# A change to a kernel

A Trainium2 kernel in raw Bass. Each change is traced through the code before it is run; then its result is given, and at the end why.

## The inputs

From the reference program:

~~~python
D_MODEL = 1024
BATCH = 1
SEQ = 256
DEPTH = 4
N_MIXERS = 3
HEAD_DIM = 64
RMS_EPS = 1e-6
NSA_HEADS = 16
NSA_GROUPS = 4
NSA_REP = NSA_HEADS // NSA_GROUPS
NSA_KV = NSA_GROUPS * HEAD_DIM
CMP_BLOCK = 32
CMP_STRIDE = 16
CMP_HIDDEN = 256
SLC_BLOCK = 64
SLC_TOPK = 16
WINDOW = 512
WIN_QBLOCK = 128
NSA_Q_CHUNK = 64
NSA_IN = NSA_HEADS * HEAD_DIM + 6 * NSA_KV + 3 * NSA_HEADS
NSA_SPLITS = [NSA_HEADS * HEAD_DIM + i * NSA_KV for i in range(7)]
MOBA_HEADS = 16
MOBA_BLOCK = 256
MOBA_TOPK = 3
MOBA_Q_CHUNK = 32
CONV_WIDTH = 3
D_FF = -(-8 * D_MODEL // (3 * 256)) * 256
DEPTH_2 = 2
GRID_W = 64
CTX_LEN = 256
Q_BLOCK = 128
ROPE_THETA = 10000.0
LN_EPS = 1e-5
D_FF_2 = 4 * D_MODEL
MLA_HEADS = 8
MLA_Q_RANK = 512
MLA_KV_RANK = 256
MLA_NOPE = 128
MLA_ROPE = 64
MLA_V = 128
NA_HEADS = 16
NA_HEAD_DIM = D_MODEL // NA_HEADS
NA_WIN_ROWS = 8
NA_WIN_COLS = 16
GQA_HEAD_DIM = 128
GQA_Q_HEADS = D_MODEL // GQA_HEAD_DIM
GQA_KV_HEADS = GQA_Q_HEADS // 4
def setup_inputs(seed=0):
    out = dict(first_inputs(seed))
    for name, value in second_inputs(seed + 1).items():
        if name != "x":
            out[name + "_2"] = value
    return out
def setup_inputs(seed=0):
    import zlib
    import numpy as np
    out = dict(_drawn_inputs(seed))
    spreads = {}
    factors = {'norm_final': 3.011,
     'nsa_cmp_pos_k': 6.396,
     'mla_q_norm_2': 8.0,
     'mla_kv_norm_2': 8.0,
     'na_b_qkv_2': 8.0,
     'na_rpb_2': 8.0}
    for name, (base, spread) in spreads.items():
        noise = np.random.default_rng([zlib.crc32(name.encode()), seed]).standard_normal(out[name].shape)
        drawn = base * np.exp(spread * noise) if base else spread * noise
        out[name] = __import__('jax').numpy.asarray(drawn.astype(out[name].dtype))
    for name, factor in factors.items():
        out[name] = (out[name] * factor).astype(out[name].dtype)
    return out
~~~

## The kernel

This version passes the check below. Parts that the changes do not touch are left out, as marked.

~~~python
from contextlib import ExitStack
import concourse.bass as bass
from concourse import mybir
from concourse.alu_op_type import AluOpType as ALU
import numpy as np
ACT = mybir.ActivationFunctionType
F32 = mybir.dt.float32
F32R = mybir.dt.float32r
AX_X = mybir.AxisListType.X
P = 128
D = 1024
S = 256
KD = D // P
# ... lines 14 to 32 left out
LAT = slice(S, 2 * S)
# ... lines 34 to 78 left out
GATE_UNITS = [n for n, (stage, j) in enumerate((stage, j) for stage, _ in PROGRAM for j in range(len(WIDTHS[stage])))
              if stage == "nsa" and j == 13]
HALF_FREED = [n for n, (stage, j) in enumerate((stage, j) for stage, _ in PROGRAM for j in range(len(WIDTHS[stage])))
# ... lines 82 to 84 left out
SMALL = {}
_at = 0
for _name, _width in [
    ("norm_mix", 4 * KD), ("rms_eps", 1), ("ident", P), ("ones", P), ("norm_ffn", 4 * KD), ("norm_final", KD), ("ada_b", MOD_TILES),
    ("ln1_g", 2 * KD), ("ln1_b", 2 * KD), ("ln2_g", 2 * KD), ("ln2_b", 2 * KD), ("q_norm", QR), ("kv_norm", KR),
    ("na_bq", KD), ("na_bk", KD), ("conv_w", 3 * KD), ("pos", 2 * 2 * CMP_BLOCK // 2), ("ln_eps", 1),
    ("zero", 1), ("valid", 2), ("cmp_mask", 2 * CS), ("causal", 2 * P),
    ("cos", S), ("sin", S),
]:
# ... lines 94 to 100 stand in the diff
    return "AD"[j % 2] if quarter < 3 else None
FIRST_SMALL = slice(0, SMALL["ones"].stop)
REST_SMALL = slice(SMALL["ones"].stop, N_SMALL)
class Counts:
    def __init__(self):
        self.n = {"unit": 0, "ada": 0, "A": 0, "D": 0, "E": 0, "mid": 0, "hid": 0, "relu": 0, "res": 0}
    def next(self, name):
        self.n[name] += 1
        return self.n[name] - 1
# ... lines 110 to 115 left out
def program(nc, weights, small, x_t, c_rows, ctx_t, na_bias, na_bv, out_t):
    with ExitStack() as ctx:
        def sem(name):
            return ctx.enter_context(nc.semaphore(name))
        def sb(name, shape, dt=F32):
            return ctx.enter_context(nc.sbuf_tensor(name, shape, dt))
# ... lines 122 to 125 left out
        X = sb("X", [P, KD, 2 * S])
# ... lines 127 to 157 left out
        r_row = sb("r_row", [P, S])
# ... lines 159 to 171 left out
        ps = ctx.enter_context(nc.psum_tensor("ps", [P, 8, 512], F32))
# ... lines 173 to 182 left out
        MEAN, TOK, SPREAD = 4, 5, 6
# ... lines 184 to 187 left out
        warm = sem("warm")
        small_loaded, rest_loaded, x_loaded = sem("small_loaded"), sem("rest_loaded"), [sem("x_loaded0"), sem("x_loaded1")]
        landed = [[sem(f"landed{i}_{h}") for h in range(2)] for i in range(SLOTS)]
        hi_split, lo_split = sem("hi_split"), sem("lo_split")
        unit_done, quarter_high = sem("unit_done"), sem("quarter_high")
        half_free = sem("half_free")
        mid_ready = sem("mid_ready")
        taken = {r: sem(f"taken_{r}") for r in "ADE"}
        c_loaded, c_late_loaded, ada_landed = sem("c_loaded"), sem("c_late_loaded"), [sem("ada_landed0"), sem("ada_landed1")]
        ada_sum, c_late_ready = sem("ada_sum"), sem("c_late_ready")
        res_sq, res_acc, sum_done = sem("res_sq"), sem("res_acc"), sem("sum_done")
        std_ready = sem("std_ready")
        ln = {e: sem(f"ln_{e}") for e in ("pair", "shift", "squared", "added", "summed", "mean", "totals", "var", "std",
                                          "recip", "spread")}
        recip_ready, spread_done = sem("recip_ready"), sem("spread_done")
        centered, x_norm = sem("centered"), sem("x_norm")
        normed, norm_hi, operand = sem("normed"), sem("norm_hi"), sem("operand")
        hid_f, hid_h, hid_ready = sem("hid_f"), sem("hid_h"), sem("hid_ready")
        low_copied, gate_scaled, silu_done = sem("low_copied"), sem("gate_scaled"), sem("silu_done")
        dve_step, act_step = sem("dve_step"), sem("act_step")
        att = {n: {e: sem(f"{n}_{e}") for e in ("s_ready", "s_taken", "exp_done", "p_ready", "t_ready",
                                                "t_taken", "pv_done", "o_hi", "o_ready")}
               for n in ("nsa0", "nsa1", "moba0", "mla0", "na0")}
        nsa_once = {e: sem(e) for e in ("gelu_t", "gates_t", "gates", "cmp_scores", "cmp_added", "cmp_shifted", "cmp_exp", "cmp_p", "cmp_t",
                                     "blocks_hi", "blocks_ready", "gelu_raw", "gelu", "gelu_ready")}
        nsa = [{e: sem(f"{e}{j}") for e in ("shifted", "blocks", "cmp_t_taken")} | nsa_once
               for j in range(2)]
        conv_hi, conv_ready = sem("conv_hi"), sem("conv_ready")
        ctx_loaded, rope_ready, mods_ready = sem("ctx_loaded"), sem("rope_ready"), sem("mods_ready")
        low = {e: sem(f"low_{e}") for e in ("squared", "totals", "std", "recip", "spread")}
        low_high = {e: sem(f"low_high_{e}") for e in ("q", "k", "pe")}
        low_split = {e: sem(f"low_split_{e}") for e in ("q", "k", "pe")}
        na_high = {e: sem(f"na_high_{e}") for e in "qk"}
# ... lines 221 to 226 stand in the diff
            if n > 0:
                eng.wait_ge(s, n)
        def raw(u, c):
            return w_raw[:, u % SLOTS, c]
        gate_at = 2 * GROUPS * CS * 2 + 2 * 2 * GROUPS * P
        gate_both = hid_lo[:, gate_at:gate_at + KD * 6 * HEADS].rearrange("p (k x c) -> p k x c", x=2, c=3 * HEADS)
        def split_parts(u, j):
            c = halves(UNIT_WIDTHS[u])[j]
            if u in GATE_UNITS and j == 1:
                return gate_both[:, :, 0, :], gate_both[:, :, 1, :], raw(u, c).rearrange("p (k c) -> p k c", c=3 * HEADS)
            return w_hi[:, u % SLOTS, c], w_lo[:, u % SLOTS, c], raw(u, c)
        def unit(cnt, rings, banks=None):
            u, made = cnt.next("unit"), []
            for j, ring in enumerate(rings):
# ... lines 241 to 255 left out
        def tail(cnt):
            units, made = [cnt.next("unit") for _ in range(2)], []
            for c in (CTX, LAT):
                for i, ring in enumerate("DA"):
# ... lines 260 to 373 left out
        c_act = [X[:, KD // 2 * j:KD // 2 * (j + 1), CTX] for j in range(2)]
# ... lines 375 to 382 left out
        LOW_RANK = (QR, KR)
# ... lines 384 to 387 left out
        mean_row = p_ring[:, 2, LAT]
# ... lines 389 to 401 left out
        block = ctx.enter_context(nc.Block())
        @block.sync
        def _(sp):
            def load(at):
                kind, n = STREAM[at]
                width = STREAM_WIDTHS[at]
                src = weights[:, at * UC:at * UC + width]
                if kind == "ada":
                    wait(sp, ada_sum, 4 + 2 * (n - 1))
                    if n == ADA_EARLY:
                        sp.wait_ge(att["mla0"]["o_ready"], MLA_H)
                    if n == MOD_LAST:
                        sp.wait_ge(att["na0"]["s_taken"], len(ITEMS["na0"]))
                    sp.dma_start(ada_w[:, n % 2, 0:width], src).then_inc(ada_landed[n % 2], 16)
                else:
                    for h, c in enumerate(halves(width)):
                        if h == 0 and n - SLOTS in HALF_FREED:
                            sp.wait_ge(half_free, HALF_FREED.index(n - SLOTS) + 1)
                        else:
                            wait(sp, unit_done, n - SLOTS + 1)
                        sp.dma_start(raw(n, c), src[:, c]).then_inc(landed[n % SLOTS][h], 16)
            load(0)
            x_rows = x_t.rearrange("(k p) t -> p k t", p=P)
            for h in range(2):
                tiles = slice(KD // 2 * h, KD // 2 * (h + 1))
                sp.dma_start(X[:, tiles, LAT], x_rows[:, tiles]).then_inc(x_loaded[h], 16)
            for at in range(1, len(STREAM)):
                load(at)
            out = out_t.rearrange("(k p) t -> p k t", p=P)
            for h in range(4):
                tiles = slice(2 * h, 2 * h + 2)
                sp.wait_ge(x_final, min(tiles.stop, END_SHARED))
                wait(sp, x_shared, tiles.stop - END_SHARED)
                sp.dma_start(out[:, tiles, :], X[:, tiles, LAT]).then_inc(stored, 16)
            sp.wait_ge(stored, 64)
        @block.tensor
        def _(pe):
            cnt = Counts()
            n = dict(tile=0, hid=0, ln=0, chain=0, squares=0, res=0, recip=0, unit=None, fresh=None)
# ... lines 441 to 454 left out
            def wide_lows(out, slot, tile, xs, stop=False):
                for k, x in enumerate(xs):
# ... lines 457 to 460 left out
            def wide_highs(out, slot, tile, xs, start, stop):
                for k, x in enumerate(xs):
# ... lines 463 to 471 left out
            def fm(out, slot, tile, xs, start=True, stop=True, tile_at=None):
                for k, x in enumerate(xs):
# ... lines 474 to 477 left out
            def tm(out, slot, cols, xs):
                for k, (xh, xl) in enumerate(xs):
# ... lines 480 to 491 left out
            def fm_unit(rings, xs, tile_at=None, each=False, between=None):
# ... lines 493 to 495 left out
                if (each or n["fresh"] is not None) and len(rings) == 2:
                    for j in range(2):
                        start_product(rings[j], made[j][1])
                    for k, x in enumerate(xs):
                        tile_at(k)
                        for j, (bank, p, (ready, _)) in enumerate(made):
# ... lines 502 to 507 left out
                for j, (bank, p, (ready, _)) in enumerate(made):
# ... lines 509 to 565 left out
            def out_units(src, tile_ready, between=None, begun=0, many=4, first="D"):
                for i in range(begun, many):
                    fm_unit(2 * ("D" if i else first), src, None if i else lambda k: pe.wait_ge(tile_ready, k + 1), i == 0,
                            between if i == 1 else None)
# ... lines 570 to 572 left out
            def layer_mean(c, bank):
                pe.wait_ge(ln["summed"], n["chain"])
                mm(ps[:, bank, 0:c.stop - c.start], ones, ln_sum[:, c], True, True).then_inc(ln["mean"], 1)
            def layer_totals(c, tok_bank, many):
                pe.wait_ge(ln["summed"], n["chain"])
# ... lines 578 to 587 left out
            def layer_spread(first, many, bank, at):
                pe.wait_ge(ln["recip"], n["chain"])
# ... lines 590 to 592 left out
                last.then_inc(ln["spread"], 1)
            def layer_sums(T):
                n["ln"] += 1
                n["chain"] += 1
                layer_totals(slice(0, T), TOK, KD)
                layer_mean(slice(0, T), MEAN)
                layer_spread(0, T // P, SPREAD, 0)
            def stream_mean(s_):
                n["chain"] += 1
# ... lines 602 to 617 left out
                        last = fm_tile(ps[:, q["bank"], 0:S], q["u"] % SLOTS, q["m"] * KD + k, xs[k], k == 0, k == KD - 1)
# ... lines 619 to 765 left out
            def run_nsa(j):
# ... lines 767 to 867 left out
                def value_piece(tt, piece, between=None):
# ... lines 869 to 875 left out
                    for k in range(many * piece, many * (piece + 1)):
# ... lines 877 to 879 left out
                        for t, (x, w) in enumerate([(xh, w_hi), (xl, w_hi), (xh, w_lo)]):
# ... lines 881 to 917 left out
            def run_moba(_):
# ... lines 919 to 934 left out
                def value_part(u, h, tt, p):
                    begin(u)
                    bank, many = BANK["A"] + p % 2, KD // 2
                    for k, (xh, xl) in enumerate(raw_tokens(tt)[many * h:many * (h + 1)]):
# ... lines 939 to 951 left out
                def lower_values():
                    u, made = unit(cnt, "AA")
                    for tt, (_, p, (ready, _)) in enumerate(made):
# ... lines 955 to 985 left out
                def out(tiles):
                    for k in tiles:
                        pe.wait_ge(m["o_ready"], k + 1)
                        for j, (bank, _, (ready, _)) in enumerate(out_made):
# ... lines 990 to 1009 left out
            def gate_up(j, xs):
                u, made = unit(cnt, "AD", pair_banks(j))
                begin(u)
                if j == 0:
                    for k, x in enumerate(xs):
                        operand_at(k)
                        for m, (bank, _, _) in enumerate(made if k < KD - 1 else ()):
# ... lines 1017 to 1019 left out
                    for m, (bank, p, (ready, _)) in enumerate(made):
# ... lines 1021 to 1025 left out
                for m, (bank, _, _) in enumerate(made):
                    wide_highs(ps[:, bank, :], u % SLOTS, m * KD, xs, True, False)
                for m, (bank, _, (ready, _)) in enumerate(made):
# ... lines 1029 to 1069 left out
            def by_stream(rings, hooks):
                units = [unit(cnt, r) for r in rings]
                for c in (CTX, LAT):
# ... lines 1073 to 1075 left out
                    for i, (u, made) in enumerate(units):
# ... lines 1077 to 1097 left out
            def low_spread(i):
# ... lines 1099 to 1101 left out
                last.then_inc(low["spread"], 1)
# ... lines 1103 to 1137 left out
            def run_mlp(i):
# ... lines 1139 to 1144 left out
                def plain_up():
# ... lines 1146 to 1149 left out
                    def arrives(k):
# ... lines 1151 to 1153 left out
                        if k == 5:
                            stay_busy(2)
                            n["ln"] += 1
                            n["chain"] += 1
                            layer_totals(slice(0, S), TOK, KD)
                            layer_mean(slice(0, S), MEAN)
                    def spreads(k):
                        if k == 2:
                            layer_spread(0, S // P, SPREAD, 0)
# ... lines 1163 to 1209 left out
                out_units(a, None, lambda: shift_mean(S), begun=1)
            pe.wait_ge(warm, 1)
            keep_warm(4)
            pe.wait_ge(small_loaded, 16)
            keep_warm(2)
            pe.wait_ge(hi_split, 2)
            keep_warm(1)
            pe.wait_ge(lo_split, 1)
            keep_warm(1)
# ... lines 1219 to 1224 stand in the diff
            n = dict(std=0, sum=0, tile=0, normed=0, ln=0, chain=0, squares=0, norm=0, low=0, step=0)
            def step(ins):
                ins.then_inc(act_step, 1)
                n["step"] += 1
            def split(u):
                for h in range(2):
                    wait(act, landed[u % SLOTS][h], 16 * (u // SLOTS + 1))
                    high, _, whole = split_parts(u, h)
                    nc.scalar.copy(high, whole).then_inc(hi_split, 1)
            def landed_half(u, j):
                wait(act, landed[u % SLOTS][j], 16 * (u // SLOTS + 1))
            def split_half(u, j):
                wait(act, landed[u % SLOTS][j], 16 * (u // SLOTS + 1))
                c = halves(UNIT_WIDTHS[u])[j]
                nc.scalar.copy(w_hi[:, u % SLOTS, c], raw(u, c)).then_inc(hi_split, 1)
# ... lines 1240 to 1244 left out
            def drain(dst, made, rows=slice(0, P), func=None, ring="A", **kw):
# ... lines 1246 to 1250 left out
                nc.scalar.activation(dst, src, func or ACT.Copy, **kw).then_inc(taken[ring], 1)
            def high_tile(dst, src):
# ... lines 1253 to 1255 left out
                nc.scalar.copy(dst, src).then_inc(norm_hi, 1)
            def raw_tile(k, gain):
                r = cnt.next("res")
                if gain is not None:
                    n["tile"] += 1
                    nc.scalar.activation(a_hi[:, k, CTX], X[:, k, LAT], ACT.Copy, scale=gain[:, k:k + 1]).then_inc(norm_hi, 1)
                wait(act, res_acc, r - 1)
                nc.scalar.activation(t_ring[:, r % 2, 0:S], X[:, k, LAT], ACT.Square).then_inc(res_sq, 1)
            def residual_tile(made, k, gain, ring="D"):
# ... lines 1265 to 1269 left out
            def residual_deviation():
                n["sum"] += 1
                act.wait_ge(sum_done, n["sum"])
                nc.scalar.activation(stat[:, 0:S // P], ps[:, STAT, 0:S // P], ACT.Sqrt, bias=col("rms_eps"), scale=1.0 / D
# ... lines 1274 to 1284 left out
            def layer_units(cols, T, layer, then=None, first="D"):
                n["ln"] += 1
                n["chain"] += 1
# ... lines 1288 to 1290 left out
                for i in range(4):
# ... lines 1292 to 1296 left out
                    for k in [[], [0, 1, 2, 3], [4, 5], [6, 7]][i]:
                        if k < 4:
                            act.wait_ge(centered, c0 + k + 1)
                        else:
                            act.wait_ge(taken["D"], made[k % 2][1] + 1)
                        wait(act, ln["added"], r0 + k - 1)
                        nc.scalar.activation(t_ring[:, k % 2, 0:T], X[:, k, cols], ACT.Square).then_inc(ln["squared"], 1)
                        if then:
                            if k == 0:
                                nc.scalar.copy(plain_hi[:, :, S:S + 1], mod_g[:, :, 0:1])
                                nc.scalar.copy(plain_hi[:, :, S + 1:PLAIN], mod_b[:, :, 0:1])
                            nc.scalar.activation(plain_hi[:, k, 0:S], X[:, k, cols], ACT.Copy, scale=mod_g[:, k, 0:1]
# ... lines 1309 to 1314 stand in the diff
                if then:
                    act.wait_ge(ln["mean"], n["chain"])
                    nc.scalar.activation(mean_row, ps[:, MEAN, 0:T], ACT.Copy, scale=-1.0 / D).then_inc(rows_ready, 1)
# ... lines 1318 to 1326 stand in the diff
                                             scale=col("ln2_g", layer * KD + k)).then_inc(x_final, 1)
            def stream_layer(ring="D"):
                n["ln"] += 1
                r0 = n["squares"]
                n["squares"] += KD + 4
                c0 = 4 * (n["ln"] - 1)
                def square(i, k, c):
                    wait(act, ln["added"], r0 + i - 1)
                    nc.scalar.activation(t_ring[:, i % 2, c], X[:, k, c], ACT.Square).then_inc(ln["squared"], 1)
# ... lines 1336 to 1338 left out
                def deviation(s_):
                    n["chain"] += 1
                    act.wait_ge(ln["var"], n["chain"])
                    nc.scalar.activation(ln_stat[:, 1, 2 * s_:2 * s_ + 2], ln_stat[:, 0, 2 * s_:2 * s_ + 2], ACT.Sqrt, bias=col("ln_eps")
                                         ).then_inc(ln["std"], 1)
                def modulated(k, c, side):
                    n["norm"] += 1
                    act.wait_ge(x_norm, n["norm"])
                    wait(act, operand, n["tile"] - 1)
                    t = turn_slot[k % 2]
                    nc.scalar.activation(t, X[:, k, c], ACT.Identity, bias=mod_b[:, k, side:side + 1], scale=mod_g[:, k, side:side + 1]
# ... lines 1350 to 1360 left out
                for i, q in enumerate(made[0:4]):
# ... lines 1362 to 1365 left out
                for k in range(KD):
                    if k == KD - 1:
                        landed_half(units[1] + 2, 0)
                        nc.scalar.copy(w_hi[:, (units[1] + 2) % SLOTS, first], raw(units[1] + 2, first)).then_inc(quarter_high, 1)
                    modulated(k, CTX, 1)
                nc.scalar.copy(w_hi[:, (units[1] + 2) % SLOTS, second], raw(units[1] + 2, second)).then_inc(hi_split, 1)
                split_half(units[1] + 2, 1)
                for i, q in enumerate(made[4:8]):
# ... lines 1374 to 1379 left out
            def attention(name, last_value):
                a, items = att[name], ITEMS[name]
                N = len(items) // 2
                for i in range(N + 2):
                    for x in range(2 * i, 2 * i + 2):
                        if i < N:
                            act.wait_ge(a["s_taken"], x + 1)
                            for r, (c, _) in enumerate(items[x]["rows"]):
                                last = nc.scalar.activation(p_slot[x % 4][:, c], p_slot[x % 4][:, c], ACT.Exp,
                                                            bias=negmax[:, x % 4, r:r + 1], scale=-1.0,
# ... lines 1390 to 1393 left out
                    for x in range(2 * i - 4, 2 * i - 2):
                        if 0 <= x and items[x]["last"]:
                            act.wait_ge(a["pv_done"], x + 1)
                            t = items[x]["tile"]
                            nc.scalar.copy(a_hi[:, t, :], ps[:, MLA_O[t % 2], :]).then_inc(a["o_hi"], 1)
                    b = i - 1
                    if 0 <= b < N:
# ... lines 1401 to 1403 left out
                        nc.scalar.copy(t_ring[:, 0:2, :].rearrange("p e (n r c) -> p r (e n) c", r=2, c=HD), turned).then_inc(a["t_taken"], 1)
            def pair_exps(name, i):
                act.wait_ge(att[name]["s_taken"], i + 1)
                rows, W = ITEMS[name][i]["rows"], WIDTH[name]
                for e in range(2):
                    for r, (c, _) in enumerate(rows):
                        at = p_pair(name, i)[:, e * W + c.start:e * W + c.stop]
                        x = len(rows) * e + r
                        last = nc.scalar.activation(at, at, ACT.Exp, bias=negmax[:, i % 4, x:x + 1], scale=-1.0,
                                                    accum_out=sums[:, i % 4, x:x + 1])
                last.then_inc(att[name]["exp_done"], 1)
            def pair_copy(name, b, banks):
# ... lines 1416 to 1419 left out
                nc.scalar.copy(t_pair(name, b).rearrange("p (n r c) -> p r n c", r=2, c=HD), turned).then_inc(att[name]["t_taken"], 1)
            def pair_high(name, b, banks):
                act.wait_ge(att[name]["pv_done"], b + 1)
                t = ITEMS[name][b]["tile"]
                nc.scalar.copy(a_hi[:, t, LAT], ps[:, banks[t % 2], 0:S]).then_inc(att[name]["o_hi"], 1)
# ... lines 1425 to 1446 left out
            def run_nsa(j):
# ... lines 1448 to 1471 left out
                def blocks_high(kv):
                    act.wait_ge(s["blocks"], kv + 3)
                    nc.scalar.copy(blk_hi[:, 16 * kv:16 * kv + 16, :], blk_n[:, 16 * kv:16 * kv + 16, :]).then_inc(s["blocks_hi"], 1)
                def sums_out(kv, u):
                    act.wait_ge(unit_done, u + 1)
                    nc.scalar.copy(gel_raw[:, kv * CMP_HIDDEN:(kv + 1) * CMP_HIDDEN], ps[:, CMP_SUM[kv], 0:CMP_HIDDEN]
# ... lines 1478 to 1498 left out
                for e in range(2):
                    for pair in range(2):
                        g = 2 * pair + e
                        ins = nc.scalar.copy(k_cmp[half(e), pair, e * CS:(e + 1) * CS], ps[half(e), bank, g * CS:(g + 1) * CS])
# ... lines 1503 to 1505 left out
                nc.scalar.copy(gates_t, ps[0:6 * HEADS, bank, 0:S]).then_inc(taken["A"], 1)
                ahead(u)
                act.wait_ge(s["gates_t"], j + 1)
                for tt in range(2):
                    ins = nc.scalar.activation(gate[:, tt, :], ps[:, GATE_BANK, tt * 3 * HEADS:(tt + 1) * 3 * HEADS], ACT.Sigmoid,
                                               scale=stat[:, tt:tt + 1])
# ... lines 1512 to 1518 left out
                def window_values(tt):
                    bank, p, (ready, count) = made[tt]
                    wait(act, ready, count)
                    nc.scalar.activation(v_sb[:, tt, KV:2 * KV], ps[:, bank, 0:KV], ACT.Copy, scale=stat[:, tt:tt + 1]
                                         ).then_inc(taken["D"], 1)
                def beside(i):
                    if i == 0:
                        act.wait_ge(s["cmp_shifted"], j + 1)
                        nc.scalar.activation(cmp_s, cmp_s, ACT.Exp, scale=HD ** -0.5).then_inc(s["cmp_exp"], 1)
                    if i == 1:
                        window_values(0)
                def behind(i):
                    if i == 1:
                        window_values(1)
                        act.wait_ge(s["cmp_t"], j + 1)
                        for b in range(2):
                            nc.scalar.copy(v_sb[:, 2, b * 512:(b + 1) * 512], ps[:, PAIR_T[b], :]).then_inc(s["cmp_t_taken"], 1)
# ... lines 1536 to 1539 left out
            def run_moba(_):
                def exps(i):
                    pair_exps("moba0", i)
                def copy(i):
                    pair_copy("moba0", i, MOBA_T)
                def high(i):
                    pair_high("moba0", i, MOBA_O)
                def evict(made, tt, unit_col):
                    bank, p, (ready, count) = made[tt]
                    wait(act, ready, count)
                    nc.scalar.activation(v_sb[:, tt, unit_col:unit_col + 2 * KV], ps[:, bank, :], ACT.Copy, scale=stat[:, tt:tt + 1]
# ... lines 1551 to 1553 left out
                for i in range(6):
                    if i > 0:
                        copy(i - 1)
                    exps(i)
                    skip("AA")
                copy(5)
# ... lines 1560 to 1565 left out
                copy(6)
# ... lines 1567 to 1577 left out
                copy(7)
# ... lines 1579 to 1584 left out
            def run_conv(_):
                skip("AD", KD)
                for i in range(4):
                    u, made = next_unit("DD")
                    for k in (2 * i, 2 * i + 1):
                        act.wait_ge(taken["D"], made[k % 2][1] + 1)
                        nc.scalar.copy(by_hi[:, k, :], conv_out[:, k, :]).then_inc(conv_hi, 1)
                    ahead(u)
                mixer_ends(col("norm_ffn", 2 * KD, KD), "A")
            def run_ffn(i):
# ... lines 1595 to 1598 left out
                def gate_up(j):
# ... lines 1600 to 1605 left out
                    nc.scalar.copy(low_slot, ps[:, at, S:2 * S]).then_inc(low_copied, 1)
# ... lines 1607 to 1611 left out
                    nc.scalar.copy(hid_hi[:, (h - h0) * S:(h - h0 + 1) * S], t_ring[:, h % 2, 0:S]).then_inc(hid_h, 1)
# ... lines 1613 to 1616 left out
                def down(k):
# ... lines 1618 to 1625 left out
                    nc.scalar.copy(down_low, ps[:, bank, S:2 * S]).then_inc(low_copied, 1)
# ... lines 1627 to 1638 left out
                def context_tile(k):
# ... lines 1640 to 1643 left out
                    nc.scalar.activation(norm_slot[k % 2], ctx_raw[:, k, :], ACT.Identity, bias=mods(0, 0, k, 1), scale=mods(0, 1, k, 1)
# ... lines 1645 to 1652 left out
            def run_enter(_):
                split(cnt.n["unit"] + 2)
                for k in range(KD):
                    n["norm"] += 1
                    act.wait_ge(x_norm, n["norm"])
                    wait(act, operand, n["tile"] - 1)
                    nc.scalar.activation(norm_slot[k % 2], X[:, k, LAT], ACT.Identity, bias=mods(0, 0, k, 0), scale=mods(0, 1, k, 0)
                                         ).then_inc(normed, 1)
                    high_tile(a_hi[:, k, LAT], norm_slot[k % 2])
            def run_mla(_):
# ... lines 1663 to 1665 left out
                def low_tiles(made, ring, dst, gain):
                    for m in range(2):
# ... lines 1668 to 1670 left out
                        nc.scalar.activation(dst[:, m, :], ps[:, bank, :], ACT.Copy, scale=gain[:, m:m + 1]).then_inc(norm_hi, 1)
# ... lines 1672 to 1677 left out
                def low_deviation(i):
                    act.wait_ge(low["totals"], i + 1)
                    nc.scalar.activation(low_stat[:, i, :], ps[:, LOW_TOK, 4 * i:4 * i + 4], ACT.Sqrt, bias=col("rms_eps"),
                                         scale=1.0 / (P * LOW_RANK[i])).then_inc(low["std"], 1)
# ... lines 1682 to 1685 left out
                low_tiles(made, "D", cq_hi[:, 2:4, :], col("q_norm", 2, 2))
# ... lines 1687 to 1694 left out
                for i in range(2):
                    u, made = next_unit("AAAA")
                    for m in range(4):
                        act.wait_ge(taken["A"], made[m][1] + 1)
                        nc.scalar.copy(a_hi[:, 4 * i + m, :], q_sb[:, 4 * i + m, :]).then_inc(low_high["q"], 1)
# ... lines 1700 to 1704 left out
                for h in range(MLA_H):
                    act.wait_ge(taken["A"], made[h][1] + 1)
                    nc.scalar.copy(k_hi[:, h, :], k_sb[:, h, :]).then_inc(low_high["k"], 1)
                vu, made = next_unit("D" * 8)
                def value(i):
# ... lines 1710 to 1712 left out
                    nc.scalar.activation(v_sb[:, tt, 512 * c:512 * c + 512], ps[:, bank, :], ACT.Copy, scale=low_stat[:, 1, tt:tt + 1]
                                         ).then_inc(taken["D"], 1)
                for i in range(7):
                    value(i)
                    if i <= QR:
                        act.wait_ge(rope_ready, QR + 1)
                        nc.scalar.copy(pe_hi[i], pe_sb[:, i, :]).then_inc(low_high["pe"], 1)
# ... lines 1720 to 1725 left out
            def run_mlp(i):
# ... lines 1727 to 1739 left out
                def plain_up(j):
                    u, _ = next_unit(PLAIN_RINGS[j])
                    ahead(u)
                    for m in range(2):
# ... lines 1744 to 1753 left out
                        nc.scalar.copy(last_hi[k], y).then_inc(hid_h, 1)
                def modulated(k):
                    n["norm"] += 1
                    act.wait_ge(x_norm, n["norm"])
                    wait(act, operand, n["tile"] - 1)
                    t = plain_out[k % 2]
                    nc.scalar.activation(t, X[:, k, LAT], ACT.Identity, bias=mod_b[:, k, 0:1], scale=mod_g[:, k, 0:1]).then_inc(normed, 1)
# ... lines 1761 to 1782 left out
            def run_na(_):
# ... lines 1784 to 1799 left out
                for i in range(4):
                    u, made = next_unit("AA")
                    for m in range(2):
# ... lines 1803 to 1805 left out
                        scaled_q = dict(scale=HD ** -0.5, bias=col("na_bq", k))
# ... lines 1807 to 1827 left out
        @block.vector
        def _(dve):
            cnt = Counts()
            n = dict(std=0, spread=0, tile=0, ln=0, ln_stream=0, chain=0, squares=0, step=0, norm=0, low=0, low_part=0)
            v = nc.vector
            def step(ins):
                ins.then_inc(dve_step, 1)
                n["step"] += 1
            def sync():
                dve.wait_ge(dve_step, n["step"])
# ... lines 1838 to 1871 left out
            def residual_deviation(inverted=False):
                if not inverted:
                    residual_reciprocal()
                n["spread"] += 1
                dve.wait_ge(spread_done, n["spread"])
            def norm_row(inverted=False):
                residual_deviation(inverted)
                step(v.tensor_copy(r_row[:, :], ps[:, STAT, 0:S]))
                sync()
            def raw_low(k, gain):
# ... lines 1882 to 1885 left out
                v.scalar_tensor_tensor(a_lo[:, k, CTX], X[:, k, LAT], gain[:, k:k + 1], a_hi[:, k, CTX].bitcast(F32),
                                       ALU.mult, ALU.subtract).then_inc(operand, 1)
            def scaled(made, dst, ring="A"):
                bank = ready(made)
                return v.tensor_tensor(dst, ps[:, bank, 0:S], r_row[:, :], ALU.mult).then_inc(taken[ring], 1)
# ... lines 1891 to 1905 left out
            def layer_scales(gname, bname, layer, next_layer, chunk):
                g, b = col(gname, layer * KD, KD), col(bname, layer * KD, KD)
                j = (next_layer * ADA_CHUNKS + chunk) * KD
                shift, scale = mod[:, j:j + KD, :], mod[:, j + KD:j + 2 * KD, :]
                step(v.tensor_tensor(mod_g[:, :, :], scale, g.unsqueeze(2).to_broadcast([P, KD, 2]), ALU.mult))
                step(v.tensor_tensor(mod_b[:, :, :], scale, b.unsqueeze(2).to_broadcast([P, KD, 2]), ALU.mult))
# ... lines 1912 to 1915 left out
            def scale_residual(k, cols):
                step(v.tensor_scalar(X[:, k, cols], X[:, k, cols], alpha_g[:, k:k + 1], alpha_b[:, k:k + 1], ALU.mult, ALU.add))
# ... lines 1918 to 1927 left out
            def layer_begins(res, cols, T, r0, first="D", split_ahead=True):
                total = ln_sum[:, 0:T]
                def residual(k, m, ring="D"):
                    bank = ready(m)
                    for c, s_ in HALVES if cols == ALL else [(LAT, 0)]:
                        src = ps[:, bank, c] if cols == ALL else ps[:, bank, 0:S]
                        last = v.scalar_tensor_tensor(X[:, k, c], src, mods(*res, k, s_), X[:, k, c], ALU.mult, ALU.add)
                    last.then_inc(taken[ring], 1)
                def shifted(k):
                    return v.scalar_tensor_tensor(X[:, k, cols], ps[:, STAT, 0:T], -1.0 / (2 * P), X[:, k, cols], ALU.mult, ALU.add)
# ... lines 1938 to 1941 left out
                v.tensor_tensor(total, X[:, 0, cols], X[:, 1, cols], ALU.add).then_inc(ln["pair"], 1)
# ... lines 1943 to 1955 left out
                step(v.tensor_tensor(total, X[:, 2, cols], X[:, 3, cols], ALU.add))
# ... lines 1957 to 1961 left out
            def layer_variance(tokens, bank):
                n["chain"] += 1
                many = tokens.stop - tokens.start
                mean, second = ln_stat[:, 1, tokens], ln_stat[:, 0, tokens]
                dve.wait_ge(ln["totals"], n["chain"])
                step(v.tensor_scalar(mean, ps[:, bank, 0:many], 1.0 / D, None, ALU.mult))
                sync()
                step(v.tensor_tensor(mean, mean, mean, ALU.mult))
                sync()
                v.scalar_tensor_tensor(second, ps[:, bank, 4:4 + many], 1.0 / D, mean, ALU.mult, ALU.subtract).then_inc(ln["var"], 1)
                dve.wait_ge(ln["mean"], n["chain"])
            def layer_recip(tokens):
                dve.wait_ge(ln["std"], n["chain"])
                v.reciprocal(ln_stat[:, 2, tokens], ln_stat[:, 1, tokens]).then_inc(ln["recip"], 1)
            def layer_units(res, cols, T, then=None, first="D"):
# ... lines 1977 to 1982 left out
                def plain_low(k):
# ... lines 1984 to 1987 left out
                    v.scalar_tensor_tensor(plain_lo[:, k, 0:S], X[:, k, cols], mod_g[:, k, 0:1], plain_hi[:, k, 0:S].bitcast(F32),
                                           ALU.mult, ALU.subtract).then_inc(plain_ready, 1)
                for i in range(2, 4):
# ... lines 1991 to 2001 left out
                    for m in range(2):
# ... lines 2003 to 2006 left out
                        ins = v.tensor_tensor(total, total, X[:, k + m, cols], ALU.add)
# ... lines 2008 to 2015 left out
                    if i < 3:
                        ahead(u)
                    if then:
                        for q in (2, 3) if i == 2 else (6, 7):
                            plain_low(q)
                tokens = slice(0, T // P)
                if then:
                    ahead(u)
                    layer_variance(tokens, TOK)
                    layer_recip(tokens)
                    return
                def center(k):
                    return v.scalar_tensor_tensor(X[:, k, cols], ps[:, MEAN, 0:T], -1.0 / D, X[:, k, cols], ALU.mult, ALU.add)
                layer_variance(tokens, TOK)
                step(center(0))
                step(center(1))
                layer_recip(tokens)
                for k in range(2, 6):
# ... lines 2034 to 2048 stand in the diff
                wait(dve, hi_split, 2 * u + j + 1)
                c = halves(UNIT_WIDTHS[u])[j]
                minus(w_lo[:, u % SLOTS, c], raw(u, c), w_hi[:, u % SLOTS, c]).then_inc(lo_split, 1)
            def stream_layer(res, ring="D"):
                sync()
                n["ln"] += 1
                r0 = n["squares"]
                n["squares"] += KD + 4
                _, shifted = layer_begins(res, ALL, 2 * S, r0, ring)
# ... lines 2058 to 2062 left out
                def arrives(q):
                    wait(dve, *q["ready"])
                    x = X[:, q["k"], q["c"]]
                    v.scalar_tensor_tensor(x, ps[:, q["bank"], 0:S], mods(*res, q["k"], int(q["c"] == CTX)), x, ALU.mult, ALU.add
                                           ).then_inc(taken[q["ring"]], 1)
                def counted(i, q):
# ... lines 2069 to 2071 left out
                    ins = v.tensor_tensor(total, total, X[:, q["k"], q["c"]], ALU.add)
# ... lines 2073 to 2077 left out
                def center(k, s_):
                    x = X[:, k, (CTX, LAT)[s_]]
                    step(v.scalar_tensor_tensor(x, ps[:, STREAM_BANKS[s_][0], 0:S], -1.0 / D, x, ALU.mult, ALU.add))
                def normalized(k, s_):
                    x = X[:, k, (CTX, LAT)[s_]]
                    n["norm"] += 1
                    v.tensor_tensor(x, x, ps[:, STREAM_BANKS[s_][2], S:2 * S], ALU.mult).then_inc(x_norm, 1)
# ... lines 2085 to 2089 left out
                def stream(s_, beside):
                    tokens = slice(2 * s_, 2 * s_ + 2)
                    dve.wait_ge(ln["mean"], n["chain"] + 1)
                    center(0, s_)
                    center(1, s_)
                    layer_variance(tokens, STREAM_BANKS[s_][1])
                    center(2, s_)
                    center(3, s_)
                    layer_recip(tokens)
                    beside(-1)
                    for k in range(4, KD):
                        center(k, s_)
                    dve.wait_ge(ln["spread"], n["chain"])
# ... lines 2103 to 2109 left out
                for i, q in enumerate(made[0:4]):
# ... lines 2111 to 2141 left out
            def mixer_ends(gain, first="D"):
                step(v.memset(sq_sum, 0.0))
                sync()
                for i in range(4):
                    ring = first if i == 0 else "D"
                    u, made = next_unit(2 * ring)
                    for m in range(2):
                        bank = ready(made[m])
                        k = 2 * i + m
                        v.tensor_tensor(X[:, k, LAT], ps[:, bank, 0:S], X[:, k, LAT], ALU.add).then_inc(taken[ring], 1)
# ... lines 2152 to 2155 left out
            def pair_reduce(name, i, banks, bias=False):
# ... lines 2157 to 2161 left out
                for e in range(2):
# ... lines 2163 to 2165 left out
                    for r, (c, mask) in enumerate(rows):
# ... lines 2167 to 2171 left out
            def pair_normalize(name, b):
# ... lines 2173 to 2183 left out
                for e in range(2):
                    for r, (c, _) in enumerate(rows):
# ... lines 2186 to 2209 left out
            def attention(name):
# ... lines 2211 to 2213 left out
                for i in range(N + 2):
                    if i < N:
# ... lines 2216 to 2218 left out
                        for x in range(2 * i, 2 * i + 2):
                            for r, (c, mask) in enumerate(items[x]["rows"]):
# ... lines 2221 to 2223 left out
                        for x in range(2 * i, 2 * i + 2):
# ... lines 2225 to 2228 left out
                            for r, (c, _) in enumerate(items[x]["rows"]):
# ... lines 2230 to 2465 left out
                    v.tensor_tensor(conv_z[:, k, :], ps[:, bank, 0:S], c, ALU.mult).then_inc(taken["D"], 1)
# ... lines 2467 to 2489 left out
                        v.tensor_tensor(y, ps[:, bank, 0:S], y, ALU.mult).then_inc(taken["D"], 1)
# ... lines 2491 to 2496 left out
            def run_ffn(i):
# ... lines 2498 to 2507 left out
                def gate_up(j):
# ... lines 2509 to 2514 left out
                    v.tensor_tensor(both[:, 0], both[:, 0], r_row[:, :], ALU.mult).then_inc(gate_scaled, 1)
# ... lines 2516 to 2518 left out
                    v.tensor_tensor(y, both[:, 0], both[:, 1], ALU.mult).then_inc(taken["D"], 1)
# ... lines 2520 to 2545 left out
                    v.tensor_tensor(x, x, total, ALU.add).then_inc(taken["D"], 1)
# ... lines 2547 to 2565 left out
            def run_enter(_):
                norm_row()
                split(cnt.n["unit"] + 2)
                for k in range(KD + 1):
                    if k < KD:
                        v.scalar_tensor_tensor(X[:, k, LAT], X[:, k, LAT], col("norm_final", k), r_row[:, :], ALU.mult, ALU.mult
                                               ).then_inc(x_norm, 1)
# ... lines 2573 to 2581 left out
                dve.wait_ge(x_norm, n["norm"])
# ... lines 2583 to 2585 left out
            def run_mla(_):
# ... lines 2587 to 2603 left out
                def low_rows(i):
                    dve.wait_ge(low["spread"], i + 1)
# ... lines 2606 to 2614 left out
                low_tiles(0, made, "D", cq_hi[:, 2:4, :], cq_lo[:, 2:4, :], col("q_norm", 2, 2))
# ... lines 2616 to 2688 left out
            def run_mlp(i):
# ... lines 2690 to 2716 left out
                def plain_up(j):
                    u, made = next_unit(PLAIN_RINGS[j])
                    if j == 0:
                        dve.wait_ge(rows_ready, 2)
# ... lines 2721 to 2723 left out
                    for m in range(2):
# ... lines 2725 to 2732 left out
                        v.tensor_tensor(z, z, r_row[:, :], ALU.mult).then_inc(plain_scaled, 1)
# ... lines 2734 to 2737 left out
                def normalize(k):
# ... lines 2739 to 2741 left out
                    v.tensor_tensor(X[:, k, LAT], X[:, k, LAT], r_row[:, :], ALU.mult).then_inc(x_norm, 1)
# ... lines 2743 to 2746 left out
                for at in range(3):
                    for q in range(4):
# ... lines 2749 to 2754 left out
                        if i == 1 and at == 2:
                            if q == 0:
                                dve.wait_ge(x_norm, n["norm"])
# ... lines 2758 to 2976 left out
    for at, (kind, _) in enumerate(STREAM):
# ... lines 2978 to 2995 left out
~~~

## The check

Each version is built for the chip and then run in the instruction-level simulator with its race detector on. The run must end, and the outputs must be finite and agree with the reference within bounds. A version can fail by a data race, a semaphore race, a deadlock, NaN or inf, wrong values, a read of memory that it has not written, or a refusal by the build. The simulator fills memory that was never written with NaN and refuses most reads of bytes that still belong to an earlier tile.

## Change 1, to the kernel above

~~~diff
--- before.py
+++ after.py
@@ -94,7 +94,8 @@
     SMALL[_name] = slice(_at, _at + _width)
     _at += _width
 N_SMALL = _at
-END_SHARED = 6
+END_SHARED = 5
+POOL_FIRST = 6
 PLAIN = S + 2
 PLAIN_RINGS = ["AA", "DD", "AA", "DD"]
 def last_ring(quarter, j):
@@ -221,6 +222,7 @@
         na_split = {e: sem(f"na_split_{e}") for e in "qk"}
         bias_loaded = [sem(f"bias_loaded{i}") for i in range(4)]
         plain_high, plain_ready, rows_ready = sem("plain_high"), sem("plain_ready"), sem("rows_ready")
+        pool_centered, pool_scaled = sem("pool_centered"), sem("pool_scaled")
         plain_scaled, plain_relu = sem("plain_scaled"), sem("plain_relu")
         bv_loaded, stored, x_final, x_shared = sem("bv_loaded"), sem("stored"), sem("x_final"), sem("x_shared")
         def wait(eng, s, n):
@@ -1219,6 +1221,16 @@
             run = dict(nsa=run_nsa, ffn=run_ffn, moba=run_moba, conv=run_conv, enter=run_enter, mla=run_mla, mlp=run_mlp, na=run_na)
             for stage_name, arg in PROGRAM:
                 run[stage_name](arg)
+        @block.gpsimd
+        def _(pool):
+            shared = [X[:, k, LAT] for k in range(POOL_FIRST, KD)]
+            pool.wait_ge(rows_ready, 3)
+            for x in shared:
+                nc.gpsimd.tensor_tensor(x, x, mean_row, ALU.add).then_inc(pool_centered, 1)
+            pool.wait_ge(rows_ready, 4)
+            for i, x in enumerate(shared):
+                pool.wait_ge(pool_centered, i + 1)
+                nc.gpsimd.tensor_tensor(x, x, r_row[:, :], ALU.mult).then_inc(pool_scaled, 1)
         @block.scalar
         def _(act):
             cnt = Counts()
@@ -1309,6 +1321,9 @@
                                                  ).then_inc(plain_high, 1)
                 if then:
                     ahead(u)
+                else:
+                    act.wait_ge(ln["mean"], n["chain"])
+                    nc.scalar.activation(mean_row, ps[:, MEAN, 0:T], ACT.Copy, scale=-1.0 / D).then_inc(rows_ready, 1)
                 act.wait_ge(ln["var"], n["chain"])
                 nc.scalar.activation(ln_stat[:, 1, 0:T // P], ln_stat[:, 0, 0:T // P], ACT.Sqrt, bias=col("ln_eps")
                                      ).then_inc(ln["std"], 1)
@@ -1318,9 +1333,10 @@
                     act.wait_ge(ln["spread"], n["chain"])
                     nc.scalar.copy(r_row[:, :], ps[:, SPREAD, 0:T]).then_inc(rows_ready, 1)
                 else:
+                    act.wait_ge(ln["spread"], n["chain"])
+                    nc.scalar.copy(r_row[:, :], ps[:, SPREAD, 0:T]).then_inc(rows_ready, 1)
                     ahead(u)
                     x0 = n["norm"]
-                    n["norm"] += KD
                     for k in range(END_SHARED):
                         act.wait_ge(x_norm, x0 + k + 1)
                         nc.scalar.activation(X[:, k, cols], X[:, k, cols], ACT.Identity, bias=col("ln2_b", layer * KD + k),
@@ -2034,15 +2050,13 @@
                     step(center(k))
                 dve.wait_ge(ln["spread"], n["chain"])
                 sync()
-                n["norm"] += KD
-                for k in range(KD):
-                    if k + 6 < KD:
-                        step(center(k + 6))
-                    if k == 6:
-                        sync()
+                n["norm"] += POOL_FIRST
+                for k in range(POOL_FIRST):
                     v.tensor_tensor(X[:, k, cols], X[:, k, cols], ps[:, SPREAD, 0:T], ALU.mult).then_inc(x_norm, 1)
                 dve.wait_ge(x_norm, n["norm"])
                 for k in range(END_SHARED, KD):
+                    if k >= POOL_FIRST:
+                        dve.wait_ge(pool_scaled, k - POOL_FIRST + 1)
                     v.tensor_scalar(X[:, k, cols], X[:, k, cols], col("ln2_g", KD + k), col("ln2_b", KD + k), ALU.mult, ALU.add
                                     ).then_inc(x_shared, 1)
             def split_half(u, j):
~~~

### Trace

1. The hunks in order.
   - `END_SHARED` goes 6→5, and `POOL_FIRST = 6` is new.
   - Semaphores `pool_centered` and `pool_scaled` are new.
   - A new GpSimd block touches X tiles 6 and 7 in LAT, `mean_row` and `r_row`.
   - ACT's final branch writes `mean_row` from the MEAN bank (4) before its wait on `ln["var"]`.
   - ACT's final branch also writes `r_row` from the SPREAD bank (6) before `ahead(u)`, and drops `n["norm"] += KD`.
   - DVE drops centering and scaling of tiles 6 and 7, and waits on `pool_scaled` before their gain and bias.

2. Which calls take the `else` branch? DVE's tail there uses `col("ln2_g", KD + k)`, fixed to layer 1, and increments `x_shared`, which only the output DMAs await. It is the final norm. The `then` call gives `rows_ready` two increments, and `plain_up` waits for 2. The final call therefore gives 3 (`mean_row`) and 4 (`r_row`), both from ACT in program order. Pool's waits for 3 and 4 name exactly those. No other printed increment of `rows_ready` exists.

3. Can ACT's new wait on `ln["mean"]` close a cycle? PE's `layer_sums` issues `layer_totals`, then `layer_mean`, both waiting on `ln["summed"]`. Only `layer_spread` waits on `ln["recip"]`. ACT has issued its squares before the new wait. DVE's `layer_variance` waits for totals, gives `var`, waits for mean and runs center(0) and center(1). ACT gives `std`, DVE gives `recip`, PE gives `spread`. The chain runs forward. ACT's second new wait, on `ln["spread"]`, comes after its own `std` increment, so it is reachable too. The exact PE call in the last stage is left out, but DVE already needed mean and spread there.

4. `ahead(u)` now follows the `r_row` copy. Could DVE or PE need a split from it before spread? `u` is the last unit of the final stage, and after it DVE's printed code reaches variance, centers and recip with no wait on `hi_split`. The body of `ahead` is not printed. Nothing shown makes the spread depend on it.

5. Pool's first access is X[6] += mean_row. The last DVE write of X[6] and X[7] is the residual, followed by the running total. ACT squares them and increments `ln["squared"]` before it writes `mean_row`. PE waits for `ln["summed"]`, then mean is incremented, ACT waits for it, and `rows_ready` reaches 3. Residual writes, total reads and square reads therefore precede Pool. The exact line of the `summed` increment is left out. PE's sums need all eight tiles, so it must follow the last of them.

6. Does DVE still center 6 or 7? Its centers are `step(center(0))`, `step(center(1))` and `range(2, 6)`: tiles 0 to 5. The removed `center(k + 6)` covered 6 and 7. Pool's loop over `range(6, 8)` does each once. The sign matches: ACT writes MEAN times -1/D and Pool adds it. The `sync()` after the spread wait covers centers 0 to 5, so the removed `if k == 6: sync()` has nothing left to cover.

7. Pool's second pass: i=0 waits `pool_centered` 1 and scales X[6], giving `pool_scaled` 1. i=1 waits 2 and scales X[7], giving 2. The Trainium skill's GPSIMD engine reference says consecutive Pool instructions do not synchronise the cores. Both passes use the same partitions per core, and the semaphore wait stands between them as well. All operands are in SBUF, none in PSUM, and a GpSimd elementwise add or multiply is legal.

8. Is `mean_row` (`p_ring[:, 2, LAT]`) still in use by someone when rewritten? Earlier readers in this stage are DVE's plain path and its `normalize`, whose products feed the down tiles and so the final sums. Anything PE read from that slot as a hidden operand also precedes its `ln["mean"]` matmul. ACT's write waits on that matmul. `r_row` is later still, behind spread, and its older DVE reads precede `summed`. After the writes, only Pool reads either one.

9. Counts on DVE: `n["norm"] += 6`, and six multiplies each increment `x_norm`. The wait for `n["norm"]` is met exactly. The tail runs k=5 with no Pool wait, after that `x_norm` wait, k=6 with `pool_scaled` ≥ 1, and k=7 with ≥ 2. That gives three `x_shared` increments. ACT takes k=0 to 4 with `x_norm` ≥ x0+1 to x0+5. Its dropped addition matters only to later norm waits, and this is the last layer. Tile 5 belongs to DVE alone.

10. Output DMAs:
    - h=0 waits x_final 2.
    - h=1 waits 4.
    - h=2 waits min(6,5)=5 and x_shared 6-5=1, so tiles 4 and 5 are covered.
    - h=3 waits 5 and x_shared 3, so tiles 6 and 7 are covered.

    No DMA starts early, and all thresholds are reached.

11. Do ACT and DVE meet in a PSUM bank? After `ln["spread"]`, ACT's `nc.scalar.copy(r_row[:, :], ps[:, SPREAD, 0:T])` and DVE's multiplies by `ps[:, SPREAD, 0:T]` both start with nothing between them. MEAN has the same shape: ACT's scaled copy may overlap `center(0)`. These are reads against reads, so no value or byte ordering is at stake. The Trainium skill's PSUM page nevertheless says two engines reading one bank and quadrant together raise `PSUM_COLLISION` on silicon. This stays open as the one real hazard: it fails if the detector counts read pairs as bank conflicts, and is harmless if a conflict needs a write. PE writes neither bank again after spread, so no write conflict exists.

12. Remaining places. The two semaphores add to a total that the printed list puts under the 256 on the core, of which some are reserved. Pool's block has no printed rival, though a left-out one cannot be excluded. r_row is F32. `p_ring`'s dtype is left out, but ACT already writes this view and a DVE path uses it. No new buffer is allocated.

13. Weighing. Counts, handshakes and data ordering close everywhere printed. The riskiest new write-side access is Pool's in-place update of X[6] and X[7], closed on entry by `pool.wait_ge(rows_ready, 3)` and on exit by `dve.wait_ge(pool_scaled, k - POOL_FIRST + 1)`. The unordered ACT and DVE reads of SPREAD and MEAN remain the main doubt and would show as a bank conflict. As they change no data, the forecast is a pass, with that reservation.

Verdict before the run: it passes the check (chance of passing: 64 in 100).

### Result

The version failed with a data race.

~~~text
PsumBankConflict: PSUM bank conflict (core 0): Activation READ(ps) and the earlier DVE READ(ps) both use PSUM bank 4, partitions 0-31, and nothing orders them: the earlier instruction is DVE instruction #3500 and engine Activation is only synchronized with DVE instructions through #3495.
Prior Instruction I-27749 : DVE TensorScalarPtr out=[dt.float32@X_set+768:[[4096, 128], [1, 256]]] in=[dt.float32@ps_set+2048:[[4096, 128], [1, 256]], -0.0009765625, dt.float32@X_set+768:[[4096, 128], [1, 256]]] op0=AluOpType.mult reverse0=False op1=AluOpType.add reverse1=False apply_transpose=False is_tensor_scalar_addr=False is_scalar_tensor_tensor=True is_tensor_tensor_scan=False negate_second_output=False  update:S[dve_step]++1
Current Instruction I-21578 : ACT Activation wait:S[ln_mean]>=6 out=[dt.float32@p_ring_set+1280:[[1536, 128], [1, 256]]] in=[dt.float32@ps_set+2048:[[4096, 128], [1, 256]], 0, -0.0009765625, 0] func=ActivationFunctionType.Copy  update:S[rows_ready]++1
~~~

## Trying a fix

Step 11 found it. DVE #3500 reads `ps_set+2048`, bank 4, and writes `X_set+768`, so it is `center(1)`; the ACT read is the new `mean_row` copy behind `ln_mean`>=6. DVE must wait for each copy, at 3 for MEAN and at 4 for SPREAD.

~~~diff
--- before.py
+++ after.py
@@ -2044,4 +2044,5 @@
                     return v.scalar_tensor_tensor(X[:, k, cols], ps[:, MEAN, 0:T], -1.0 / D, X[:, k, cols], ALU.mult, ALU.add)
                 layer_variance(tokens, TOK)
+                dve.wait_ge(rows_ready, 3)
                 step(center(0))
                 step(center(1))
@@ -2051,4 +2052,5 @@
                 dve.wait_ge(ln["spread"], n["chain"])
                 sync()
+                dve.wait_ge(rows_ready, 4)
                 n["norm"] += POOL_FIRST
                 for k in range(POOL_FIRST):
~~~

Both ACT copies now finish before DVE reads their banks. ACT's MEAN copy needs no center, and its SPREAD copy needs only `std`, `recip` and `spread`, all available before DVE's second wait, so no cycle forms. Increment 4 follows 3 on ACT, which keeps the counts safe. The remaining risk is a fault hidden until now in Pool's path or in the reuse of `mean_row`, where some lines are left out; it looks small. Chance of passing: 88 in 100.

The patched version passed the check.

The pass confirms that the missing order was the fault. The patch cures it, though it was not run on a chip. No run tested the `rows_ready` 4 wait alone, and no message named the `SPREAD` pair, so that hunk rests on the same rule. DVE could instead read `mean_row` and `r_row` behind the same waits.

## Why change 1 failed

The rule is on the Trainium skill's PSUM page: two engines may not use one bank and quadrant at once, even if both only read. Overlapping ScalarE and VectorE reads there raised the collision error (status 1004) on every execute measured and mostly returned wrong data. Before the change ACT read neither bank in the final branch, and in the `then` branch DVE returns before `center`.

The trace in hindsight. Step 11 found the overlap on MEAN, though it named `center(0)` and the message names `center(1)`, and then misjudged it: "These are reads against reads, so no value or byte ordering is at stake." The same PSUM page that it cites says colliding readers mostly get wrong data, and its entry on banks says "reads against reads included". The step left open whether read pairs count, though the page had settled that for the chip, and step 13 forecast a pass with "As they change no data", which is false by the page.

The printed code was enough: both engines wait on the same `ln["mean"]` increment, and no edge lay between ACT's copy and `center(0)` or `center(1)`. The later centers already followed the copy, through ACT's `std` increment and `layer_recip`. The counts in steps 2, 9 and 10 hold on a recount. The `SPREAD` pair of step 11 had the same shape, and the patched version orders it as well.

To carry over. When a change adds a second engine's access to a PSUM bank and quadrant, look for an order between the two accesses, direct or through other engines; a shared wait on the producer releases both and orders neither, and on trn2 a read against a read in one bank and quadrant is a conflict.
